# A change to a kernel

A Trainium2 kernel in Tile. Each change is traced through the code before it is run; then its result is given, and at the end why.

## The inputs

From the reference program:

~~~python
D_MODEL = 4096
BATCH = 1
SEQ = 256
DEPTH = 1
H_A = 16
QK_NOPE = 128
QK_ROPE = 64
QK_DIM_A = QK_NOPE + QK_ROPE
V_DIM_A = 128
Q_LORA = 1024
KV_LORA = 512
ROPE_THETA = 10000.0
H_B = 16
HEAD_DIM_B = 128
IDX_HEADS = 32
IDX_DIM = 64
TOPK_MAX = 256
N_BUCKETS = 32
MAX_DISTANCE = 128
Q_BLOCK = 128
EPS = 1e-6
WIDTH_A = H_A * V_DIM_A
WIDTH_B = H_B * HEAD_DIM_B
COL_SIZES = [
    Q_LORA,
    KV_LORA,
    QK_ROPE,
    H_B * HEAD_DIM_B,
    HEAD_DIM_B,
    HEAD_DIM_B,
    IDX_HEADS * IDX_DIM,
    IDX_DIM,
    IDX_HEADS,
    WIDTH_A,
    WIDTH_B,
    D_MODEL,
    D_MODEL,
]
IN_COLS = int(sum(COL_SIZES))
SPLIT_POINTS = [int(v) for v in np.cumsum(COL_SIZES)[:-1]]
kernel_name = "hybrid_mla_dsa_gated_merge"
_drawn_inputs = setup_inputs
def setup_inputs(seed: int = 0) -> dict:
    key = jax.random.key(seed)
    ks = jax.random.split(key, 20)
    f32 = jnp.float32
    nrm = lambda k, shape, fan: jax.random.normal(k, shape, f32) * (fan ** -0.5)
    gain = lambda k, n: 1.0 + 0.05 * jax.random.normal(k, (n,), f32)
    x = jax.random.normal(ks[0], (BATCH, SEQ, D_MODEL), f32)
    offset = jax.random.randint(ks[1], (BATCH, 1), 0, 1024, dtype=jnp.int32)
    positions = offset + jnp.arange(SEQ, dtype=jnp.int32)[None, :]
    return {
        "x": x,
        "positions": positions,
        "g_pre": gain(ks[2], D_MODEL),
        "w_in": nrm(ks[3], (D_MODEL, IN_COLS), D_MODEL),
        "g_q_lat": gain(ks[4], Q_LORA),
        "g_kv_lat": gain(ks[5], KV_LORA),
        "w_uq": nrm(ks[6], (Q_LORA, H_A * QK_DIM_A), Q_LORA),
        "w_ukv": nrm(ks[7], (KV_LORA, H_A * (QK_NOPE + V_DIM_A)), KV_LORA),
        "g_qn_a": gain(ks[8], QK_DIM_A),
        "g_kn_a": gain(ks[9], QK_DIM_A),
        "g_qn_b": gain(ks[10], HEAD_DIM_B),
        "g_kn_b": gain(ks[11], HEAD_DIM_B),
        "t5_bias": 0.5 * jax.random.normal(ks[12], (N_BUCKETS, H_B), f32),
        "p_a": nrm(ks[13], (WIDTH_A, D_MODEL), WIDTH_A),
        "p_b": nrm(ks[14], (WIDTH_B, D_MODEL), WIDTH_B),
        "w_o": nrm(ks[15], (D_MODEL, D_MODEL), D_MODEL),
    }
def setup_inputs(seed=0):
    import zlib
    import numpy as np
    out = dict(_drawn_inputs(seed))
    spreads = {}
    factors = {'g_pre': 3.266,
     'g_q_lat': 8.0,
     'g_kv_lat': 8.0,
     'g_qn_a': 8.0,
     'g_kn_a': 8.0,
     'g_qn_b': 8.0,
     'g_kn_b': 8.0,
     't5_bias': 3.109}
    for name, (base, spread) in spreads.items():
        noise = np.random.default_rng([zlib.crc32(name.encode()), seed]).standard_normal(out[name].shape)
        drawn = base * np.exp(spread * noise) if base else spread * noise
        out[name] = __import__('jax').numpy.asarray(drawn.astype(out[name].dtype))
    for name, factor in factors.items():
        out[name] = (out[name] * factor).astype(out[name].dtype)
    return out
~~~

## The kernel

This version passes the check below. Parts that the changes do not touch are left out, as marked.

~~~python
from collections import deque
from contextlib import ExitStack
import concourse.bass as bass
import concourse.tile as tile
from concourse import mybir
from concourse._compat import with_exitstack
from concourse.masks import make_identity
F32 = mybir.dt.float32
F32R = mybir.dt.float32r
BF16 = mybir.dt.bfloat16
I32 = mybir.dt.int32
AF = mybir.ActivationFunctionType
# ... lines 13 to 15 left out
P = 128
S = 256
D = 4096
KT = D // P
# ... lines 20 to 29 left out
C_GA, C_GB, C_MA, C_MB = 6048, 8096, 10144, 14240
@with_exitstack
def kernel_body(ctx: ExitStack, tc: tile.TileContext, x, positions, g_pre, w_in, g_q_lat,
                               g_kv_lat, w_uq, w_ukv, g_qn_a, g_kn_a, g_qn_b, g_kn_b, t5_bias, p_a, p_b,
                               w_o, cst, out):
    nc = tc.nc
    xf = x[0]
    of = out[0]
    cp = ctx.enter_context(tc.tile_pool(name="consts", bufs=1))
    ident = cp.tile([P, P], F32, name="ident")
    r = cp.tile([P, 2], F32, name="r")
    cp.tile([P, (-(nc.sbuf_base + 2 * 32 + P * 4) % 512) // 4], F32, name="fill")
    big = ctx.enter_context(tc.tile_pool(name="big", bufs=1))
    rp = ctx.enter_context(tc.tile_pool(name="fill2", bufs=1, side="right"))
    rp.tile([P, 120], F32, name="fill2")
    st_stack = ExitStack()
    st = st_stack.enter_context(tc.tile_pool(name="stream", bufs=1, side="right"))
    wk_stack = ExitStack()
    cq = wk_stack.enter_context(tc.tile_pool(name="consts2", bufs=1))
    ps_acc = ctx.enter_context(tc.tile_pool(name="ps_acc", bufs=2, space=PSUM))
    ps_tr = ctx.enter_context(tc.tile_pool(name="ps_tr", bufs=2, space=PSUM))
    ps_at = ctx.enter_context(tc.tile_pool(name="ps_at", bufs=2, space=PSUM))
# ... lines 52 to 58 stand in the diff
            self.eng, self.fixed, self.rate, self.credit = eng, fixed, rate, 0.0
        def __getattr__(self, name):
            fn = getattr(self.eng, name)
            def call(*args, **kw):
                out = args[0] if args else kw["out"]
                size = out
                if name in ("tensor_reduce",):
                    size = args[1] if len(args) > 1 else kw["in_"]
                n = 1
                for v in size.shape[1:]:
                    n *= v
                self.credit -= self.fixed + n * self.rate
                return fn(*args, **kw)
            return call
    dve = Meter(nc.vector, 0.07, 1.0 / 960)
    act = Meter(nc.scalar, 0.2, 1.0 / 1400)
    def copy_scaled(dst, src, scale=None):
        if scale is None:
            act.copy(dst, src)
        else:
            act.activation(dst, src, AF.Copy, scale=scale)
    def split(hi, lo, src, g=None):
        copy_scaled(hi, src, g)
        if g is None:
            dve.tensor_tensor(lo, src, hi.bitcast(F32), op=ALU.subtract)
        else:
            dve.scalar_tensor_tensor(lo, src, g, hi.bitcast(F32), op0=ALU.mult, op1=ALU.subtract)
# ... lines 86 to 89 left out
    def split_stacked(t, src):
        for e in range(2):
            own, other = slice(64 * e, 64 * e + 64), slice(64 - 64 * e, 128 - 64 * e)
            act.copy(t[e][own], src[own])
            dve.tensor_tensor(t[e][other], src[own], t[e][own].bitcast(F32), op=ALU.subtract)
    def flat(t):
        return t.rearrange("p a t -> p (a t)")
# ... lines 97 to 106 left out
    held = {"acc": 0, "nat": 0}
    LIMIT = {"nat": 3, "s": 2, "pth": 2, "qth": 2, "o": 2, "sq": 1, "mts": 2}
    def acquire(what):
        while held.get(what, 0) >= LIMIT[what]:
            yield
        held[what] = held.get(what, 0) + 1
# ... lines 113 to 115 left out
    def spawn(gen, ready=None, lane="prep", space=1):
        pending.append((gen, ready, lane, space))
    def step(g):
        try:
            next(g)
# ... lines 121 to 123 left out
    def tick(share=(1.4, 1.6)):
        clock["t"] += 1
        for p in list(pending) if not clock["stalled"] else ():
            gen, ready, lane, space = p
            if clock["t"] >= lanes.get(lane, 0) and (ready is None or ready()):
                pending.remove(p)
                active.append(gen)
# ... lines 131 to 134 left out
        for g in list(active):
# ... lines 136 to 138 left out
            if not step(g):
                active.remove(g)
    def idle():
        while len(active) > 1 or pending:
            yield
    def drain():
        while active or pending:
# ... lines 146 to 148 left out
    def stream(stat, w, segs, done, pre=None, each=None, now=True):
        spec = (stat, w, segs, done, pre, each)
# ... lines 151 to 154 left out
    LOOK_SPLIT, LOOK_LO, LOOK_DMA = 2, 2, 6
    def run_streams():
        units = plan
        raws, his, los = {}, {}, {}
        n = len(units)
        def dma(i):
            if i >= n or i in raws:
                return
            (_, w, segs, *_), u = units[i]
            raw = raws[i] = st.tile([P, 2, 512], F32, name="raw", bufs=4)
            for k0, k1 in ((0, 1), (1, 2)) if i == 0 else ((0, 2),):
                o = 0
                for c0, wd in segs:
                    nc.sync.dma_start(
                        raw[:, k0:k1, o:o + wd],
                        w[(u * 2 + k0) * P:(u * 2 + k1) * P, c0:c0 + wd].rearrange("(k p) c -> p k c", p=P))
# ... lines 171 to 173 left out
        def width(i):
            return sum(s[1] for s in units[i][0][2])
        def k_parts(i):
            return (slice(0, 1), slice(1, 2)) if i < 2 else (slice(0, 2),)
        def hi_part(i):
            if i >= n or i in his:
                return
            t = his[i] = st.tile([P, 2, 512], F32R, name="hi", bufs=LOOK_SPLIT + 1)
            for ks in k_parts(i):
                nc.scalar.copy(t[:, ks, :width(i)], raws[i][:, ks, :width(i)])
        def lo_part(i):
# ... lines 185 to 187 left out
            t = los[i] = st.tile([P, 2, 512], F32R, name="lo", bufs=LOOK_LO + 1)
            for ks in k_parts(i):
                nc.vector.tensor_tensor(t[:, ks, :wd], raws[i][:, ks, :wd], his[i][:, ks, :wd].bitcast(F32),
                                        op=ALU.subtract)
            raws[i] = None
# ... lines 193 to 199 left out
        h0 = his[0] = st.tile([P, 2, 512], F32R, name="hi", bufs=LOOK_SPLIT + 1)
        l0 = los[0] = st.tile([P, 2, 512], F32R, name="lo", bufs=LOOK_LO + 1)
        def load_g():
# ... lines 203 to 206 left out
            nc.vector.tensor_copy(h0[:, 0, :], raws[0][:, 0, :])
        x_half(0, load_g)
        nc.scalar.copy(h0[:, 1, :], raws[0][:, 1, :])
        for kk in range(2):
            nc.vector.tensor_tensor(l0[:, kk, :], raws[0][:, kk, :], h0[:, kk, :].bitcast(F32), op=ALU.subtract)
# ... lines 212 to 219 left out
        for i, (spec, u) in enumerate(units):
            stat, w, segs, done, pre, each = spec
            if u == 0:
                if pre is not None:
                    pre()
                while held["acc"] >= 2:
# ... lines 226 to 228 left out
                accs[id(spec)] = [acc[:, 0], acc[:, 1]], acc
            accm, acc = accs[id(spec)]
# ... lines 231 to 239 left out
            for kk in range(2):
                k = 2 * u + kk
                xh, xl = stat[1](k)
                if i == 0:
                    for m in range(2):
                        ms = slice(m * P, (m + 1) * P)
                        nc.tensor.matmul(accm[m][:, :wd], xh[:, ms], his[0][:, kk, :wd], start=k == 0, stop=False)
                        nc.tensor.matmul(accm[m][:, :wd], xl[:, ms], his[0][:, kk, :wd], start=False, stop=False)
# ... lines 248 to 251 left out
                    for m in range(2):
                        ms = slice(m * P, (m + 1) * P)
                        nc.tensor.matmul(accm[m][:, :wd], xh[:, ms], los[0][:, kk, :wd], start=False, stop=False)
                else:
                    for m in range(2):
                        ms = slice(m * P, (m + 1) * P)
                        mm3(accm[m][:, :wd], xh[:, ms], xl[:, ms], his[i][:, kk, :wd], los[i][:, kk, :wd],
                            k == 0, k == nk - 1)
                if kk == 0:
                    if each is not None:
# ... lines 262 to 264 left out
            if k == nk - 1:
                active.insert(0, done(acc))
    zeros = cq.tile([P, 512], BF16, name="zeros")
    nc.vector.memset(zeros, 0.0)
    busy_bank = ps_at.tile([P, 2, S], F32, name="at")
    def keep_busy(n):
        for _ in range(n):
            nc.tensor.matmul(flat(busy_bank), zeros[:, :P], zeros, start=True, stop=True)
# ... lines 273 to 280 left out
    def rsqrt_mean(dst, ssum, n, n_el):
        dve.tensor_scalar(dst, ssum, 1.0 / n, EPS, op0=ALU.mult, op1=ALU.add)
        nc.gpsimd.tensor_tensor(dst, dst, nhalf[:, :n_el], op=ALU.pow)
# ... lines 284 to 295 left out
    wk = wk_stack.enter_context(tc.tile_pool(name="work", bufs=1))
    b_stack = ExitStack()
    bp = b_stack.enter_context(tc.tile_pool(name="bpool", bufs=1))
# ... lines 299 to 306 left out
    def split_blocks(hi, lo, k0, tr, g0, between=None):
        if between is not None:
            between()
        for a in range(2):
            copy_scaled(hi[:, k0 + a, :], tr[:, a * S:(a + 1) * S], gcol(g0 + a))
        for a in range(2):
            dve.scalar_tensor_tensor(lo[:, k0 + a, :], tr[:, a * S:(a + 1) * S], gcol(g0 + a),
                                     hi[:, k0 + a, :].bitcast(F32), op0=ALU.mult, op1=ALU.subtract)
    xth, xtl = [], []
    for c in range(8):
        xth.append(big.tile([P, 4, S], F32R, name=f"h{c}"))
        xtl.append(big.tile([P, 4, S], F32R, name=f"l{c}"))
    stat_x = (KT, lambda k: (xth[k // 4][:, k % 4, :], xtl[k // 4][:, k % 4, :]))
    xnat = {}
    def x_dma(c, part=None):
# ... lines 322 to 325 left out
        b0, b1 = (0, 512) if part is None else (256 * part, 256 * part + 256)
# ... lines 327 to 357 left out
    def x_dma_consts():
        g2 = wk.tile([P, 2, S], F32, name="s", bufs=2)[:16, 0, :P]
        nc.gpsimd.dma_start(cst_sb, cst)
        nc.gpsimd.dma_start(g2[0:8, :], g_q_lat.rearrange("(k p) -> k p", p=P))
        nc.gpsimd.dma_start(g2[8:12, :], g_kv_lat.rearrange("(k p) -> k p", p=P))
        for i, g in ((12, g_qn_b), (13, g_kn_b), (14, g_qn_a), (15, g_kn_a)):
            nc.gpsimd.dma_start(g2[i:i + 1, :], g[None, 0:P])
# ... lines 365 to 369 left out
        for s4 in range(4):
# ... lines 371 to 374 left out
        def later():
# ... lines 376 to 445 left out
    def rope(dst, src, tab):
        tmp = wk.tile([P, 2, 2, 64], F32, name="ropetmp")
        if len(src.shape) == 3:
            tmp = tmp[:, :, 0, :]
            lo, hi = (slice(None), slice(None), slice(0, 32)), (slice(None), slice(None), slice(32, 64))
        else:
            lo = (slice(None), slice(None), slice(None), slice(0, 32))
            hi = (slice(None), slice(None), slice(None), slice(32, 64))
# ... lines 454 to 456 left out
        dve.tensor_tensor(dst, dst, tmp, op=ALU.add)
    def prep_rope():
        ang = bp.tile([P, 2, 32], F32, name="ang")
        t1 = bp.tile([P, 2, 32], F32, name="rt1")
        t2 = bp.tile([P, 2, 32], F32, name="rt2")
        sn = bp.tile([P, 2, 32], F32, name="sn")
        cs = bp.tile([P, 2, 32], F32, name="cs")
# ... lines 464 to 473 left out
        act.activation(t2, ang, AF.Sin, bias=zero1, scale=0.5)
        act.activation(cs, t1, AF.Sin, bias=zero1)
        yield
        dve.scalar_tensor_tensor(sn, t2, 2.0, cs, op0=ALU.mult, op1=ALU.mult)
        dve.scalar_tensor_tensor(t1, t2, -2.0, t2, op0=ALU.mult, op1=ALU.mult)
        dve.tensor_scalar(cs, t1, 1.0, None, op0=ALU.add)
        for m in range(2):
            for gi, tab, reps in ((0, rope_q, 2), (1, rope_k, 1)):
                g1, g2 = grot[:, gi, 0:32], grot[:, gi, 32:64]
# ... lines 483 to 492 left out
    def t5():
# ... lines 494 to 514 left out
        for g4 in range(16):
# ... lines 516 to 525 left out
            for m in range(2):
                dst = bias[:, m].rearrange("p h (b g) -> p b h g", b=4)
# ... lines 528 to 533 left out
    def evac(acc, width, scale):
        dst = yield from get_nat()
# ... lines 536 to 552 left out
        lg = ps_at.tile([P, 2, S], F32, name="at")
# ... lines 554 to 567 left out
    def done_qi(j):
        def done(acc):
# ... lines 570 to 585 left out
    def topk():
        yield
        for _ in range(TOPK // 8):
# ... lines 589 to 593 left out
        dve.tensor_scalar(score, score, -2.0e38, NEG, op0=ALU.is_gt, op1=ALU.mult)
        dve.tensor_tensor(score, score, cm, op=ALU.add)
        for h4 in range(4):
            for m in range(2):
                yield
                dst = bias[:, m, h4 * 4:(h4 + 1) * 4, :]
                dve.tensor_tensor(dst, dst, score[:, m, None, :].to_broadcast([P, 4, S]), op=ALU.add)
            state["masked"] = h4
    def softmax_pv(s, nmx, sign, vh, vl, o_dst):
# ... lines 603 to 608 left out
        for m in range(2):
            dve.tensor_scalar(s[:, m, :], s[:, m, :], sm[:, m:m + 1], None, op0=ALU.mult)
# ... lines 611 to 615 left out
        split(flat(ph), flat(pl), transpose4(lambda sc, m: s[:, m, sc * P:(sc + 1) * P]))
# ... lines 617 to 619 left out
        pv = ps_at.tile([P, 2, S], F32, name="at")
        for sc in range(2):
            mm3(pv[:, 0, :], vh[:, sc, :], vl[:, sc, :], ph[:, sc, :], pl[:, sc, :], sc == 0, sc == 1)
        release("pth")
        act.copy(o_dst, pv[:, 0, :])
# ... lines 625 to 630 left out
    def b_prep(qn, cell, j):
# ... lines 632 to 635 left out
        dve.tensor_reduce(rq, sq.rearrange("p m (h d) -> p m h d", d=P), axis=AX.X, op=ALU.add)
# ... lines 637 to 640 left out
        for hp in range(2):
            yield from acquire("qth")
            qh, ql = q_pair_tiles()
            split(flat(qh), flat(ql), transpose4(lambda a, m: qn[:, m, (hp * 2 + a) * P:(hp * 2 + a + 1) * P]),
                  gcol(G_QB))
            if hp == 0:
                dve.tensor_scalar(rq, rq, P ** -0.5, None, op0=ALU.mult)
# ... lines 648 to 652 left out
    def b_head(cell, j, hh):
# ... lines 654 to 659 left out
        lg = ps_at.tile([P, 2, S], F32, name="at")
        for m in range(2):
            ms = slice(m * P, (m + 1) * P)
# ... lines 663 to 666 left out
        for m in range(2):
            dve.scalar_tensor_tensor(s[:, m, :], lg[:, m, :], cell["rq"][:, m, hh:hh + 1], bias[:, m, h, :],
                                           op0=ALU.mult, op1=ALU.add)
# ... lines 670 to 676 left out
    def done_qb(j):
        def done(acc):
# ... lines 679 to 683 left out
            for hh in range(4):
                spawn(b_head(cell, j, hh), lane="head", space=3,
                      ready=lambda hh=hh: hh // 2 in cell and state.get("masked", -1) == 3)
            yield
        return done
    def chunk_qb(j):
        stream(stat_x, w_in, [(C_QB + 512 * j, 512)], done_qb(j))
    def gate(br, j, now=True):
        c0 = (C_GA if br == "a" else C_GB) + 512 * j
        def post(sg):
            gos = []
            for hp in range(2):
# ... lines 696 to 698 left out
                gos.append(go)
            yield
            yield
            for hp in range(2):
# ... lines 703 to 709 left out
                dve.tensor_tensor(go, tr, o, op=ALU.mult)
                h0 = 4 * j + 2 * hp
                nc.gpsimd.dma_start(go_d[0 if br == "a" else 1][:, h0:h0 + 2, :], go)
# ... lines 713 to 717 left out
        def done(acc):
# ... lines 719 to 722 left out
            for m in range(2):
                dve.scalar_tensor_tensor(sg[:, m, :], acc[:, m, :], r[:, m:m + 1], sg[:, m, :],
                                         op0=ALU.mult, op1=ALU.mult)
# ... lines 726 to 728 left out
        return stream(stat_x, w_in, [(c0, 512)], done, now=now)
# ... lines 730 to 732 left out
    def open_a():
        b_stack.close()
        A["stack"] = ExitStack()
        ap = A["ap"] = A["stack"].enter_context(tc.tile_pool(name="apool", bufs=1))
# ... lines 737 to 742 left out
    def latent(cn, i, dsth, dstl, k0, g0):
# ... lines 744 to 754 left out
        if i == 1:
            dve.tensor_tensor(A["r2"], A["ssl"][:, :, 0], A["ssl"][:, :, 1], op=ALU.add)
# ... lines 757 to 759 left out
    def done_latent(i):
        def done(acc):
# ... lines 762 to 768 left out
        return done
    stream(stat_x, w_in, [(C_CQ, 512)], done_latent(0))
    stream(stat_x, w_in, [(C_CQ + 512, 512)], done_latent(1))
    stream(stat_x, w_in, [(C_CKV, 512)], done_latent(2))
    stat_q = (8, lambda k: (A["cqh"][:, k, :], A["cql"][:, k, :]))
    stat_k = (4, lambda k: (A["ckh"][:, k, :], A["ckl"][:, k, :]))
    def a_q(qn, cell):
# ... lines 776 to 782 left out
        split(flat(qh), flat(ql), transpose4(lambda a, m: q4[:, m, a, 0:P]), gcol(G_QA))
# ... lines 784 to 788 left out
        dve.tensor_reduce(rq, sq[:, :, :384].rearrange("p m (h d) -> p m h d", d=192), axis=AX.X, op=ALU.add)
# ... lines 790 to 799 left out
        dve.tensor_scalar(rq, rq, -(192.0 ** -0.5), None, op0=ALU.mult)
        cell["rq"] = rq
        cell["q"] = (qh, ql, qre)
    def a_k(kn, cell, pr):
# ... lines 804 to 811 left out
        dve.tensor_reduce(rk, sq4, axis=AX.X, op=ALU.add)
        release("sq")
        dve.tensor_tensor(rk, rk, sskr[:, :, None].to_broadcast([P, 2, 2]), op=ALU.add)
# ... lines 815 to 818 left out
        split(vh, vl, kv4[:, :, :, P:])
# ... lines 820 to 830 left out
        while pr > 0 and ("a", 2 * pr - 1) not in started:
# ... lines 832 to 834 left out
        split(flat(kth), flat(ktl), transpose4(lambda a, m: knn[:, m, a, :]), gcol(G_KA))
# ... lines 836 to 838 left out
        split(flat(krh), flat(krl), transpose4(lambda a, m: krp[:, m, a].rearrange("p r d -> p (r d)")))
        cell["k"] = (kth, ktl, krh, krl)
        cell["v"] = (vh, vl)
    def a_head(cell, pr, a):
# ... lines 843 to 850 left out
        lg = ps_at.tile([P, 2, S], F32, name="at")
        for m in range(2):
            ms = slice(m * P, (m + 1) * P)
# ... lines 854 to 858 left out
        started.add(("a", 2 * pr + a))
        s = f32_tile()
        nmx = wk.tile([P, 2], F32, name="nmx", bufs=4)
        for m in range(2):
            dve.tensor_tensor_reduce(out=s[:, m, :], in0=lg[:, m, :], in1=cm[:, m, :],
                                     scale=cell["rq"][:, m, a:a + 1], scalar=3.0e38, op0=ALU.add, op1=ALU.min,
# ... lines 865 to 875 left out
            spawn(a_k(kn, cell, pr), ready=lambda: pr == 0 or ("a", 2 * pr - 1) in o_done)
            for a in range(2):
                spawn(a_head(cell, pr, a), lane="head", space=3,
                      ready=lambda: "q" in cell and "k" in cell)
            yield
        return (stream(stat_q, w_uq, [(384 * pr, 384)], done_q, now=False),
                stream(stat_k, w_ukv, [(512 * pr, 512)], done_k, now=False))
    started = set()
    q0, k0 = pair(0)
    plan += q0 + k0
    for pr, (br, j) in enumerate((("b", 0), ("b", 1), ("a", 0), ("b", 2), ("a", 1), ("b", 3), ("a", 2)), 1):
        g = gate(br, j, now=False)
        qu, ku = pair(pr)
        c1, c2 = GCUT
        plan += g[:c1] + qu + g[c1:c2] + ku + g[c2:]
    gate("a", 3)
# ... lines 892 to 897 stand in the diff
        A["stack"].close()
        wk_stack.close()
        F["px"] = ctx.enter_context(tc.tile_pool(name="sumpool", bufs=1))
        F["pa"] = ctx.enter_context(tc.tile_pool(name="wide", bufs=1))
    def split_w(hi, lo, src):
        nc.scalar.copy(hi, src)
# ... lines 904 to 913 stand in the diff
    def a_sums(sums, a):
        v = nc.vector.tensor_tensor
        a11, a21, a12, a22 = (a[:, :, q, :] for q in range(4))
        s1, s2, s4 = (sums[:, :, q, :] for q in range(3))
        v(s1, a21, a22, op=ALU.add)
        v(a21, a21, a11, op=ALU.subtract)
        v(s2, s1, a11, op=ALU.subtract)
        v(s4, a12, s2, op=ALU.subtract)
    def pair_of(q, p):
        return flat(F[q][p // 2][:, 2 * (p % 2):2 * (p % 2) + 2, :])
    def pack(ps, t, tiles=None):
        n = len(ps)
        a = t[:, 0:512 * n].rearrange("p (c q t) -> p c q t", c=n, q=4)
        sums = t[:, 512 * n:896 * n].rearrange("p (c q t) -> p c q t", c=n, q=3)
        hl = {q: [pair_of(q, p) for p in ps] for q in "hl"}
        for i in range(n):
# ... lines 930 to 936 stand in the diff
        for i in range(n):
            nc.vector.tensor_tensor(hl["l"][i][:, P:2 * P], a[:, i, 1, :], hl["h"][i][:, P:2 * P].bitcast(F32),
                                    op=ALU.subtract)
        nc.vector.tensor_tensor(xl, sums, xh.bitcast(F32), op=ALU.subtract)
    def wraw():
        return F["pa"].tile([P, 4, 512], F32, name="wraw", bufs=3)
    def out_sig(d, sg, b):
        nc.gpsimd.dma_start(sig_d[d][:, 512 * b:512 * b + 512].rearrange("(m p) c -> p m c", p=P), sg)
    def done_ma(b):
        def done(acc):
            if b == 0:
                yield from idle()
                open_wide()
            sg = wraw()[:, 0:2, :]
            for m in range(2):
                nc.scalar.activation(sg[:, m, :], acc[:, m, :], AF.Sigmoid, scale=r[:, m:m + 1])
# ... lines 953 to 955 left out
        return done
    def each_pack(u):
        cc = {4: 0, 10: 1, 1: 2, 7: 3}.get(u)
        if cc is not None:
            pack((4 * cc, 4 * cc + 2), flat(wraw()))
    for b in range(2):
        units_b = stream(stat_x, w_in, [(C_MA + 512 * b, 512)], done_ma(b), each=each_pack if b else None, now=False)
        plan += units_b[::2] + units_b[1::2]
    sched = []
    def block(w, c0, order, end, npairs=16, base=0, sets="cs"):
        seq = [(u[0], int(u[1:])) if isinstance(u, str) else u for u in order]
        b = {"w": w, "c0": c0, "end": end, "base": base, "sets": sets, "on": set(), "c": None, "s": None, "ev": None}
        prods = [i for i, u in enumerate(seq) if u[0] in "sp"]
        last_s = max([i for i in prods if seq[i][0] == "s"], default=None)
        for i, (kind, p) in enumerate(seq):
            sched.append({"kind": kind, "p": p, "b": b if kind in "sp" else None, "last_s": i == last_s,
                          "last": i == prods[-1], "at": prods.index(i) if i in prods else None})
    def bank_set(which):
        if which == "c":
            tr = [bank() for _ in range(2)]
            at = [flat(ps_at.tile([P, 2, S], F32, name="at")) for _ in range(2)]
            return [tr[0], tr[1], at[0], at[1]]
        t = [ps_acc.tile([P, 2, 512], F32, name="acc") for _ in range(2)]
        return [t[0][:, 0], t[0][:, 1], t[1][:, 0], t[1][:, 1]]
    def banks_c(b):
        if b["c"] is None:
            b["c"] = dict(zip(QUARTERS, bank_set(b["sets"][0])))
        return b["c"]
    def banks_s(b):
        if b["s"] is None:
            b["s"] = dict(zip(("p1", "p7", "p5", "p6"), bank_set(b["sets"][1])))
        return b["s"]
# ... lines 988 to 1004 stand in the diff
            row = (2 * p + kk) * P
            nc.sync.dma_start(flat(t[:, 2 * q:2 * q + 2, :]), b["w"][row:row + P, b["c0"]:b["c0"] + 1024])
    def new_a(c):
# ... lines 1008 to 1047 stand in the diff
                nc.vector.tensor_tensor(lo, src, hi.bitcast(F32), op=ALU.subtract)
            return
        raw = raws[i]
        if kind == "s":
            t = tops[i] = wsum()
            v = nc.vector.tensor_tensor
            v(t[:, 0:2, :], raw[:, 3, None, :].to_broadcast([P, 2, 512]), raw[:, 1:3, :], op=ALU.subtract)
            v(t[:, 2, :], raw[:, 1, :], t[:, 1, :], op=ALU.subtract)
            v(raw[:, 3, :], raw[:, 0, :], t[:, 2, :], op=ALU.subtract)
        h = his[i] = F["pa"].tile([P, 4, 512], F32R, name="whi", bufs=3)
        l = los[i] = F["pa"].tile([P, 4, 512], F32R, name="wlo", bufs=3)
# ... lines 1059 to 1066 stand in the diff
        new = id(o) not in b["on"]
        b["on"].add(id(o))
        mm3(o, ah, al, bh, bl, new, stop)
    def unit_s(i, u):
        b = u["b"]
        p = b["base"] + u["p"]
        h, l = pair_of("h", p), pair_of("l", p)
        xh, xl = SUMS[p]
        bh, bl, th, tl = his[i], los[i], hits[i], lots[i]
        sb = banks_s(b)
        def q(t, j):
            return t[:, j * P:(j + 1) * P]
        end = u["last_s"]
        product(b, sb["p5"], q(xh, 0), q(xl, 0), th[:, 1, :], tl[:, 1, :], end)
        product(b, sb["p6"], q(xh, 1), q(xl, 1), th[:, 2, :], tl[:, 2, :], end)
        product(b, sb["p7"], q(h, 1), q(l, 1), th[:, 0, :], tl[:, 0, :], end)
        product(b, sb["p1"], q(h, 0), q(l, 0), bh[:, 2, :], bl[:, 2, :], end)
        cb = banks_c(b)
        product(b, cb[0, 0], q(h, 2), q(l, 2), bh[:, 0, :], bl[:, 0, :], False)
        product(b, cb[0, 1], q(xh, 2), q(xl, 2), bh[:, 1, :], bl[:, 1, :], False)
        product(b, cb[1, 0], q(h, 3), q(l, 3), bh[:, 3, :], bl[:, 3, :], False)
    def unit_p(i, u, after=None):
        b = u["b"]
        cb = banks_c(b)
        for m, h in QUARTERS:
            for kk in range(2):
                k = 2 * (b["base"] + u["p"]) + kk
                ah, al = F["h"][k // 4][:, k % 4, m * P:(m + 1) * P], F["l"][k // 4][:, k % 4, m * P:(m + 1) * P]
# ... lines 1095 to 1104 stand in the diff
        v(e[0, 1], s["p6"], e[0, 0], op=ALU.add)
        v(e[1, 0], s["p7"], e[0, 1], op=ALU.add)
        v(e[0, 1], s["p5"], e[0, 1], op=ALU.add)
        v(e[1, 1], s["p5"], e[1, 0], op=ALU.add)
    def sum_late(b, m, h, cs=slice(0, 512)):
        e = b["ev"][m, h]
# ... lines 1111 to 1117 stand in the diff
    def end_sig(d, c0):
        def end(b):
            def finish(m):
                for h in range(2):
                    e = b["ev"][m, h]
                    nc.scalar.activation(e, e, AF.Sigmoid, scale=r[:, m:m + 1])
                    nc.gpsimd.dma_start(sig_d[d][m * P:(m + 1) * P, c0 + 512 * h:c0 + 512 * h + 512], e)
            later.append((2, lambda: join(b, 1)))
            later.append((3, lambda: finish(0)))
            later.append((5, lambda: finish(1)))
        return end
    mixed = "p3 p5 s0 s1 p7 s2 s4 p9 s6 p11 s8 s10 p13 s12 s14 p15".split()
    gates = [(1, 0)] + [(d, cb) for cb in range(1, 4) for d in range(2)]
    for n, (d, cb) in enumerate(gates):
        order = mixed
        if n == 0:
            order = "p1 p3 s0 k1 p5 s2 p7 s4 p9 s6 p11 s8 s10 p13 s12 s14 p15".split()
        if n == len(gates) - 1:
# ... lines 1136 to 1180 stand in the diff
        nc.gpsimd.dma_start(b["ev"][m, h], at_out(xf, b["c0"], m, h), accum_op=ALU.add)
    def end_out(b):
        def finish():
            for q in QUARTERS:
                add_x(b, *q)
            for q in QUARTERS:
                nc.gpsimd.dma_start(at_out(of, b["c0"], *q), b["ev"][q])
        later.append((2, lambda: join(b, 1)))
        later.append((3, finish))
# ... lines 1190 to 1196 stand in the diff
            order = "p3 p5 s0 s1 p7 s2 s4 p9 s6 s8 p11 s10 s12 s14 p13 p15".split()
        block(w_o, 1024 * cb, order, end_out if cb < 3 else None, sets=("sc", "cs")[cb % 2])
    def on_unit(u):
# ... lines 1200 to 1240 stand in the diff
                    sums_early(b)
                    if b["end"] is None:
                        for q in QUARTERS:
                            add_x(b, *q)
            elif u["kind"] == "p" and u["last"] and b["end"] is None:
                def after(m, h):
                    for q in range(2) if (m, h) == (1, 1) else (None,):
                        cs = slice(0, 512) if q is None else slice(256 * q, 256 * q + 256)
# ... lines 1249 to 1255 stand in the diff
            if b is not None and u["last"] and b["end"] is not None:
                b["end"](b)
            for d in (raws, tops, los, hits, lots):
                d.pop(i, None)
    def pre(*fs):
        def go():
            for f, i in fs:
                f(i)
        return go
    at_end[-5] = pre((raw_dma, 0))
    at_end[-3] = pre((raw_dma, 1))
    at_end[-2] = pre((prep, 0))
    at_end[-1] = pre((raw_dma, 2), (prep, 1))
    ctx.enter_context(tc.manual_schedule())
    run_streams()
    drain()
    st_stack.close()
    run_wide()
def _constants():
# ... lines 1275 to 1277 left out
    for b in range(N_BUCKETS):
        if b == 0:
            thr[b] = -1.0e9
        elif b < half:
# ... lines 1282 to 1289 left out
_INS = ["x", "positions", "g_pre", "w_in", "g_q_lat", "g_kv_lat", "w_uq", "w_ukv", "g_qn_a", "g_kn_a",
        "g_qn_b", "g_kn_b", "t5_bias", "p_a", "p_b", "w_o"]
def kernel(**inputs):
# ... lines 1293 to 1300 left out
    for name, a in feeds:
        arrays[f"in_{name}"] = a
        args.append(nc.dram_tensor(f"in_{name}", a.shape, _mybir.dt.from_np(a.dtype), kind="ExternalInput").ap())
    o = nc.dram_tensor("out_0", (1, S, D), F32, kind="ExternalOutput").ap()
# ... lines 1305 to 1308 left out
~~~

## The check

Each version is built for the chip and then run in the instruction-level simulator with its race detector on. The run must end, and the outputs must be finite and agree with the reference within bounds. A version can fail by a data race, a semaphore race, a deadlock, NaN or inf, wrong values, a read of memory that it has not written, or a refusal by the build. The simulator fills memory that was never written with NaN and refuses most reads of bytes that still belong to an earlier tile. Tile gives a tile its slot at its first write; tiles of one tag take their slots in the order in which the code first writes them, while other ready work may be reordered; a deadlock over slots is found when the kernel is built.

## Change 1, to the kernel above

~~~diff
--- before.py
+++ after.py
@@ -52,7 +52,8 @@
     dp = ctx.enter_context(tc.tile_pool(name="scratch", bufs=1, space=bass.MemoryType.DRAM))
     ob_d = dp.tile([P, NH, S], F32, name="ob_d")
     go_d = [dp.tile([P, NH, S], F32, name=f"go_d{i}") for i in range(2)]
-    mt_d = dp.tile([P, KT, S], F32, name="mt_d")
+    mt_d = [dp.tile([P, KT, S], F32R, name=f"mt_d{i}") for i in range(2)]
+    ms_d = [dp.tile([P, 9, 3, P], F32R, name=f"ms_d{i}") for i in range(2)]
     sig_d = [dp.tile([S, D], F32, name=f"sig_d{i}") for i in range(2)]
     class Meter:
         def __init__(self, eng, fixed, rate):
@@ -892,6 +893,7 @@
     F = {"h": xth, "l": xtl}
     SUMS = {}
     EXTRA = 1
+    PACKED_HEADS = (6, 10, 12, 14)
     QUARTERS = [(m, h) for m in range(2) for h in range(2)]
     wide_stack = ExitStack()
     def open_wide():
@@ -904,10 +906,9 @@
         nc.vector.tensor_tensor(lo, src, hi.bitcast(F32), op=ALU.subtract)
     def wsum():
         return F["pa"].tile([P, 3, 512], F32, name="wsum")
-    def sum_tiles(ps):
-        name = 8 if EXTRA in ps else ps[0] // 4
-        pool = F["px" if name < 8 else "py"]
-        hl = [pool.tile([P, len(ps), 3, P], F32R, name=f"{q}{name}") for q in ("xh", "xl")]
+    def sum_tiles(g):
+        ps = (4 * g, 4 * g + 2) if g < 4 else (EXTRA,)
+        hl = [F["px" if g < 4 else "py"].tile([P, len(ps), 3, P], F32R, name=f"{q}{g}") for q in ("xh", "xl")]
         for i, p in enumerate(ps):
             SUMS[p] = flat(hl[0][:, i]), flat(hl[1][:, i])
         return hl
@@ -930,7 +931,7 @@
             nc.vector.tensor_tensor(t[:, 512 * i:512 * i + 512], hl["h"][i].bitcast(F32), hl["l"][i].bitcast(F32),
                                     op=ALU.add)
         a_sums(sums, a)
-        xh, xl = sum_tiles(ps) if tiles is None else tiles
+        xh, xl = tiles or sum_tiles(4 if EXTRA in ps else ps[0] // 4)
         for i in range(n):
             nc.scalar.copy(hl["h"][i][:, P:2 * P], a[:, i, 1, :])
         nc.scalar.copy(xh, sums)
@@ -988,17 +989,14 @@
     raws, tops, his, los, hits, lots = {}, {}, {}, {}, {}, {}
     asked = set()
     def raw_dma(i):
-        if i >= len(sched) or i in asked:
+        if i >= len(sched) or i in asked or sched[i]["kind"] not in "spg":
             return
         asked.add(i)
         u = sched[i]
         kind, p, b = u["kind"], u["p"], u["b"]
-        if kind not in "spgm":
-            return
         t = raws[i] = wraw()
-        if kind in "gm":
-            src = go_d[p // 2][:, 8 * (p % 2):8 * (p % 2) + 8, :] if kind == "g" else mt_d[:, 8 * p:8 * p + 8, :]
-            nc.sync.dma_start(flat(t), src.rearrange("p k t -> p (k t)"))
+        if kind == "g":
+            nc.sync.dma_start(flat(t), flat(go_d[p // 2][:, 8 * (p % 2):8 * (p % 2) + 8, :]))
             return
         for kk in range(2):
             q = 1 - kk if kind == "s" else kk
@@ -1008,40 +1006,51 @@
         F["h"][c] = big.tile([P, 4, S], F32R, name=f"h{c}")
         F["l"][c] = big.tile([P, 4, S], F32R, name=f"l{c}")
         return F["h"][c], F["l"][c]
-    def sum_parts():
-        return [F["pb"].tile([P, 3, 512], F32R, name=q, bufs=F["nsum"]) for q in ("whs", "wls")]
+    def tail_set():
+        return F["pb"].tile([P, 6, 512], F32R, name="set1")
+    def sum_parts(b):
+        F["nset"] = 1 - F.get("nset", 1)
+        if F["nset"] and b["w"] is not p_a and b["w"] is not p_b:
+            t = tail_set()
+            return t[:, 0:3], t[:, 3:6]
+        F["nset"] = 0
+        return [F["pb"].tile([P, 3, 512], F32R, name=f"set0{q}") for q in "hl"]
+    def branch_set():
+        if "set" not in F:
+            F["set"] = tail_set()
+        return F["set"]
+    def misc():
+        return branch_set()[:, 0:4].bitcast(F32)
+    def evc():
+        return F["pb"].tile([P, 512], F32, name="evc", bufs=2)
+    def quarter_tiles():
+        return [evc(), evc()] + [branch_set()[:, i].bitcast(F32) for i in (4, 5)]
     def prep(i):
         if i >= len(sched) or i in his:
             return
         u = sched[i]
         kind, p = u["kind"], u["p"]
         his[i] = None
-        if kind == "t":
+        if kind in "tl":
             return
         if kind == "k":
             pack((p,), flat(wsum()), F.pop("late", None))
             return
-        if kind in "gm":
-            raw = flat(raws[i])
+        if kind in "gd":
+            raw = flat(raws[i]) if kind == "g" else flat(misc())
             hl = [new_a(2 * p + q) for q in range(2)]
             parts = [(flat(hl[q][0]), flat(hl[q][1]), raw[:, 1024 * q:1024 * q + 1024]) for q in range(2)]
-            if kind == "m" or p % 2:
-                n = 1 if (kind, p) == ("m", 3) else 2
-                ps = (4 * p, 4 * p + 2)
-                w = flat(wsum())
-                rc = raw.rearrange("p (c q t) -> p c q t", c=2, q=8)
-                xh, xl = sum_tiles(ps)
-                if n == 1:
+            ps = [q for q in range(2) if 4 * p + 2 * q in (PACKED_HEADS if kind == "g" else (12,))]
+            if ps:
+                n, c = len(ps), slice(ps[0], ps[-1] + 1)
+                xh, xl = sum_tiles(p)
+                if kind == "d":
                     F["late"] = xh[:, 1:2], xl[:, 1:2]
-                todo = [(w[:, 0:384 * n], rc[:, 0:n, 0:4], xh[:, 0:n], xl[:, 0:n])]
-                if kind == "m" and EXTRA // 4 == p:
-                    i = EXTRA % 4 // 2
-                    eh, el = sum_tiles((EXTRA,))
-                    todo.append((w[:, 768:1152], rc[:, i:i + 1, 4:8], eh, el))
-                for t, a, eh, el in todo:
-                    sums = t.rearrange("p (c q t) -> p c q t", q=3, t=P)
-                    a_sums(sums, a)
-                    parts.insert(0, (eh, el, sums))
+                w = flat(wsum())[:, 0:384 * n]
+                a_sums(w.rearrange("p (c q t) -> p c q t", q=3, t=P),
+                       raw.rearrange("p (c q t) -> p c q t", c=2, q=8)[:, c, 0:4])
+                parts.insert(0, (xh[:, c].rearrange("p c q t -> p (c q t)"),
+                                 xl[:, c].rearrange("p c q t -> p (c q t)"), w))
             for hi, _, src in parts:
                 nc.scalar.copy(hi, src)
             for hi, lo, src in parts:
@@ -1059,8 +1068,7 @@
         n = 3 if kind == "s" else 4
         split_w(h[:, :n, :], l[:, :n, :], raw[:, :n, :])
         if kind == "s":
-            ht, lt = sum_parts()
-            hits[i], lots[i] = ht, lt
+            ht, lt = hits[i], lots[i] = sum_parts(u["b"])
             split_w(ht, lt, t)
             split_w(h[:, 3, :], l[:, 3, :], raw[:, 3, :])
     def product(b, o, ah, al, bh, bl, stop):
@@ -1095,10 +1103,10 @@
                 product(b, cb[m, h], ah, al, his[i][:, 2 * kk + h, :], los[i][:, 2 * kk + h, :], u["last"] and kk == 1)
             if after is not None:
                 after(m, h)
-    def ev_tiles(name="ev"):
-        return {q: F["pb"].tile([P, 512], F32, name=f"{name}{i}") for i, q in enumerate(QUARTERS)}
+    def ev_tiles():
+        return [F["pb"].tile([P, 512], F32, name=f"ev{i}") for i in range(4)]
     def sums_early(b):
-        e = b["ev"] = ev_tiles("ew" if b["w"] is p_b else "ev")
+        e = b["ev"] = dict(zip(QUARTERS, quarter_tiles() if b["w"] is p_b else ev_tiles()))
         s = b["s"]
         v = nc.vector.tensor_tensor
         nc.scalar.copy(e[0, 0], s["p1"])
@@ -1111,7 +1119,11 @@
         nc.vector.tensor_tensor(e[:, cs], b["c"][m, h][:, cs], e[:, cs], op=ALU.add)
     def join(b, m):
         for h in range(2):
-            t = F["pb"].tile([P, 512], F32, name="evc", bufs=2)
+            if b["w"] is p_a:
+                t = F["px"].tile([P, 2, 3, P], F32R, name="xh0" if h == 0 else "xl0")
+                t = t.rearrange("p c q t -> p (c q t)")[:, 0:512].bitcast(F32)
+            else:
+                t = evc()
             nc.scalar.copy(t, b["c"][m, h])
             nc.gpsimd.dma_start(b["ev"][m, h], t, accum_op=ALU.add)
     later = []
@@ -1136,45 +1148,84 @@
             order = mixed[:15] + ["g0", "p15"]
         block(w_in, (C_MA, C_MB)[d] + 1024 * cb, order, end_sig(d, 1024 * cb), sets=("cs", "sc")[n % 2])
     def load_sig(d, cb):
-        t = F["sig"] = F["pb"].tile([P, 4, 512], F32, name="misc")
-        for m in range(2):
-            nc.gpsimd.dma_start(flat(t[:, 2 * m:2 * m + 2, :]), sig_d[d][m * P:(m + 1) * P, 1024 * cb:1024 * cb + 1024])
-    def end_branch(b):
+        for m in range(2):
+            nc.gpsimd.dma_start(flat(misc()[:, 2 * m:2 * m + 2, :]),
+                                sig_d[d][m * P:(m + 1) * P, 1024 * cb:1024 * cb + 1024])
+    def times_sig(e, m):
+        for h in range(2):
+            nc.vector.tensor_tensor(e[m, h], e[m, h], misc()[:, 2 * m + h, :], op=ALU.mult)
+    def end_pa(b):
+        def finish(m):
+            times_sig(b["ev"], m)
+            if m == 1:
+                load_sig(1, b["c0"] // 1024)
+        F["merged"] = b["ev"]
+        later.append((2, lambda: join(b, 1)))
+        later.append((3, lambda: finish(0)))
+        later.append((5, lambda: finish(1)))
+    def end_pb(b):
         def finish():
-            for m, h in QUARTERS:
-                nc.vector.tensor_tensor(e[m, h], e[m, h], F["sig"][:, 2 * m + h, :], op=ALU.mult)
-                if b["w"] is p_b:
+            for m in range(2):
+                times_sig(b["ev"], m)
+                for h in range(2):
                     a = F["merged"][m, h]
-                    nc.vector.tensor_tensor(a, a, e[m, h], op=ALU.add)
-            if b["w"] is p_a:
-                F["merged"] = e
-        e = b["ev"]
+                    nc.vector.tensor_tensor(a, a, b["ev"][m, h], op=ALU.add)
         for q in QUARTERS:
             sum_late(b, *q)
         later.append((1, finish))
     def transpose_merged(cb):
         banks = bank_set("c")
         e = F["merged"]
-        t = F["pb"].tile([P, 4, 512], F32, name="misc")
+        dst = quarter_tiles() if cb < 3 else [misc()[:, j, :] for j in range(4)]
         for j2 in range(4):
             for a in range(2):
                 for m in range(2):
                     j = 2 * j2 + a
                     nc.tensor.transpose(banks[j2][:, a * S + m * P:a * S + (m + 1) * P],
                                         e[m, j // 4][:, (j % 4) * P:(j % 4 + 1) * P], ident)
-            nc.scalar.copy(t[:, j2, :], banks[j2])
-        nc.gpsimd.dma_start(mt_d[:, 8 * cb:8 * cb + 8, :].rearrange("p k t -> p (k t)"), flat(t))
+            nc.scalar.copy(dst[j2], banks[j2])
+        if cb < 3:
+            later.append((1, lambda: keep_merged(cb, dst)))
+    def keep_merged(cb, raw):
+        hi, lo = branch_set()[:, 0:4], [t.bitcast(F32R) for t in raw]
+        hls = [(cb, sum_tiles(0))]
+        packed = [(0, hls[0][1], 0), (2, hls[0][1], 1)]
+        if EXTRA // 4 == cb:
+            hls.append((4, sum_tiles(4)))
+            packed.append((EXTRA % 4, hls[1][1], 0))
+        for j, (_, xl), i in packed:
+            a_sums(xl[:, i:i + 1].bitcast(F32), raw[j].rearrange("p (c q t) -> p c q t", c=1, q=4))
+        js = sorted(range(4), key=lambda j: any(j == p[0] for p in packed))
+        for j in js:
+            nc.scalar.copy(hi[:, j], raw[j])
+        for _, (xh, xl) in hls:
+            nc.scalar.copy(xh, xl.bitcast(F32))
+        for j in js:
+            nc.vector.tensor_tensor(lo[j], raw[j], hi[:, j].bitcast(F32), op=ALU.subtract)
+        for _, (xh, xl) in hls:
+            nc.vector.tensor_tensor(xl, xl.bitcast(F32), xh.bitcast(F32), op=ALU.subtract)
+        nc.gpsimd.dma_start(flat(mt_d[0][:, 8 * cb:8 * cb + 8, :]), flat(hi))
+        for j in range(4):
+            nc.gpsimd.dma_start(flat(mt_d[1][:, 8 * cb + 2 * j:8 * cb + 2 * j + 2, :]), lo[j])
+        for g, hl in hls:
+            for q, t in enumerate(hl):
+                nc.gpsimd.dma_start(ms_d[q][:, 2 * g:2 * g + t.shape[1]], t)
+    def load_merged(c):
+        for q, t in enumerate(new_a(c)):
+            nc.gpsimd.dma_start(flat(t), flat(mt_d[q][:, 4 * c:4 * c + 4, :]))
+        for g in {0: (0, 4), 2: (1,), 4: (2,)}.get(c, ()):
+            for q, t in enumerate(sum_tiles(g)):
+                nc.gpsimd.dma_start(t, ms_d[q][:, 2 * g:2 * g + t.shape[1]])
     for cb in range(4):
-        oa = f"p0 p1 p2 t{cb - 1} p3 s4 p5 s6 p7".split()
-        ob = "p0 p1 p2 s4 p3 s6 p5 p7".split()
+        oa = f"p0 p1 p2 t{cb - 1} p3 p4 p5 s6 p7".split()
+        ob = "p0 p1 s2 p3 s4 p5 s6 p7".split()
         if cb == 0:
-            oa = "p0 p1 g1 p2 p3 p5 g2 s4 s6 p7".split()
-            ob = "p0 p1 g3 p2 p3 s4 p5 s6 p7".split()
+            oa = "p0 p1 g1 p2 p3 g2 p4 p5 g3 s6 p7".split()
         elif cb == 3:
-            oa = "p0 p1 p2 t2 p3 s4 p5 m0 s6 p7".split()
-            ob = "p0 p1 p2 s4 p3 m1 p5 s6 p7".split()
-        block(p_a, 1024 * cb, oa, end_branch, sets="sc")
-        block(p_b, 1024 * cb, ob, end_branch, base=8, sets="cs")
+            oa = "p0 p1 p2 t2 p3 p4 p5 l1 s6 p7".split()
+            ob = "p0 l2 p1 l3 s2 p3 l0 s4 l4 p5 l5 s6 p7".split()
+        block(p_a, 1024 * cb, oa, end_pa, sets="sc")
+        block(p_b, 1024 * cb, ob, end_pb, base=8, sets="cs")
     def at_out(ap, c0, m, h):
         return ap[m * P:(m + 1) * P, c0 + 512 * h:c0 + 512 * h + 512]
     def add_x(b, m, h):
@@ -1190,7 +1241,7 @@
     for cb in range(4):
         order = mixed
         if cb == 0:
-            order = "p3 p5 t3 p7 m2 p9 s0 s1 p11 s2 s4 m3 p13 s6 s8 p14 s10 s12 p15".split()
+            order = "p3 p5 t3 p7 p9 d3 s0 s1 p11 s2 s4 p13 s6 s8 p14 s10 s12 p15".split()
         elif cb == 1:
             order = mixed[:4] + ["k14"] + mixed[4:]
         elif cb == 3:
@@ -1200,41 +1251,32 @@
         b = u["b"]
         if b["w"] is p_a and u["at"] == 6:
             load_sig(0, b["c0"] // 1024)
-        if b["w"] is p_b and u["at"] == 2:
-            load_sig(1, b["c0"] // 1024)
-    def open_pb(n):
-        if n:
-            F["pbs"].close()
-        else:
-            F["py"] = ctx.enter_context(tc.tile_pool(name="sumpool2", bufs=1, side="right"))
-        F["pbs"] = ctx.enter_context(ExitStack())
-        F["pb"] = F["pbs"].enter_context(tc.tile_pool(name=f"wide2{n}", bufs=1, side="right"))
-        F["nsum"] = 1 if n == 1 else 2
-        if n == 1:
-            sum_parts(), ev_tiles("ev"), ev_tiles("ew")
     def run_wide():
-        open_pb(0)
-        first = {id(w): next(i for i, u in enumerate(sched) if u["b"] is not None and u["b"]["w"] is w)
-                 for w in (p_a, w_o)}
+        F["py"] = ctx.enter_context(tc.tile_pool(name="sumpool2", bufs=1, side="right"))
+        F["pb"] = ctx.enter_context(tc.tile_pool(name="wide2", bufs=1, side="right"))
+        units = [i for i, u in enumerate(sched) if u["b"] is not None]
+        loads = [i for i, u in enumerate(sched) if u["kind"] in "spg"]
+        done = 1
         for i, u in enumerate(sched):
             b = u["b"]
-            if i == first[id(p_a)] + 5:
-                open_pb(1)
-            if i == first[id(w_o)] + 4:
-                open_pb(2)
             if b is not None:
                 on_unit(u)
-            prep(i + 2)
-            for j in range(3, 6):
-                raw_dma(i + j)
-            for n, f in list(later):
-                later.remove((n, f))
-                if n > 1:
-                    later.append((n - 1, f))
-                else:
-                    f()
+                upto = next((j for j in units if j > i and sum(i < k <= j for k in units) == 2), len(sched) - 1)
+                while done < upto:
+                    done += 1
+                    prep(done)
+                for j in [j for j in loads if j > done][:3]:
+                    raw_dma(j)
+                for n, f in list(later):
+                    later.remove((n, f))
+                    if n > 1:
+                        later.append((n - 1, f))
+                    else:
+                        f()
             if u["kind"] == "t":
                 transpose_merged(u["p"])
+            elif u["kind"] == "l":
+                load_merged(u["p"])
             elif u["kind"] == "s":
                 unit_s(i, u)
                 if u["last_s"]:
@@ -1249,7 +1291,7 @@
                         sum_late(b, m, h, cs)
                         nc.sync.dma_start(at_out(of, b["c0"], m, h)[:, cs], b["ev"][m, h][:, cs])
                 unit_p(i, u, after)
-            elif u["kind"] == "p" and u["last"] and b["w"] in (w_in, w_o):
+            elif u["kind"] == "p" and u["last"] and b["w"] is not p_b:
                 unit_p(i, u, lambda m, h, b=b: join(b, 0) if (m, h) == (0, 1) else None)
             elif u["kind"] == "p":
                 unit_p(i, u)
~~~

### Trace

1. Hunks in order.
- `mt_d` becomes an F32R hi/lo pair; `ms_d` [P,9,3,P] is new.
- `PACKED_HEADS = (6,10,12,14)`.
- `sum_tiles(g)`: tags xh/xl 0..3 in px, 4 in py; `pack` follows.
- `raw_dma` serves kinds s, p, g only.
- Tags `set1` ([P,6,512]), `set0h`, `set0l`; `misc` and `quarter_tiles` are views of one `set1` tile plus `evc`; kinds d, l.
- `sum_parts(b)`; `sums_early` takes `quarter_tiles` for p_b.
- `join` for p_a stages in tags xh0/xl0.
- `end_pa`, `end_pb`, `keep_merged`, `load_merged`, new orders.
- w_o block 0 uses d3.
- One `wide2` pool; lookahead and `later` count product units only.
- p_a's last unit calls `join(b, 0)`.

2. Space per partition. `wide2`: set1 12 KiB, set0h+set0l 12, evc 4, ev0..3 8, total 36 KiB. The old first pool held whs/wls 24 + ev 8 + evc 4 = 36 KiB. xh4/xl4 match the old xh8/xl8 at 1.5 KiB each. No growth.

3. Lookahead. First gate: p1 p3 s0 k1 p5. With `done = 1`, i=0 preps index 2; i=1 preps k1 and p5, after unit p1 has read pair 1 unmodified. One step preps at most two loads (g plus a unit), and three were requested earlier, so `raws[i]` exists. Each new `wraw` follows a prep that freed one of 3 slots; `whi` holds units i, i+1, i+2 in 3 slots.

4. g units. g0 is prepped at s12 of the last gate and replaces chunks 0,1 (pairs 0–3), already read. g1 comes at p_a p0, g2 at p2, g3 at p4, all after p15 of w_in. `ps` gives g0 none, g1 [1] (pair 6), g2 [1] (pair 10), g3 [0,1] (12, 14). The s units are p_a s6 and p_b s2, s4, s6 with base 8: pairs 6, 10, 12, 14. The unwritten halves SUMS[4] and SUMS[8] have no reader, since p4 and p_b p0 are plain units.

5. Can single-slot `set0` deadlock in p_b? At s2, `prep(s4)` writes a new set0 that needs the matmuls of s2 to finish. Those need s2's operands, prepped at p0, and the acc banks, which are p_a's c banks. `join(b, 1)` with count 2 runs at p_b p1, so its ACT copies precede the blocked write. `finish(0)` queues behind it but feeds no s2 matmul. The same holds at s4 for s6, and no cycle forms.

6. Lifetime of `F["set"]`. It is first written by `load_sig(0, 0)` at p_a s6 (`at == 6`), long after the last w_in reader of tag set1. Per block:
- `times_sig` m=0 at p_b s2, m=1 at s4, then `load_sig(1)`.
- `sums_early` at s6 writes columns 4, 5 and two evc tiles.
- `end_pb` finish runs at the next p0.
- t writes `quarter_tiles` after p2.
- `keep_merged` at p3 writes columns 0:4 and sends them out.
- `load_sig(0)` at s6 overwrites them, a write-after-read on one tile that Tile tracks.

Every read has a write before it.

7. Handover to w_o. `nset` is 0 after p_b, so s0 takes `tail_set()`. Does it arrive while `misc()` is still needed? Finish runs at p3, t3 writes `misc()[:, j]` after p5, and at p7 `upto` is s0: the `while` preps d3, then s0. d3 is the last access of `F["set"]`, so the slot frees in order. s1 takes set0, s2 set1; in block 3, s14 is prepped at s10 and waits only on matmuls whose operands are ready.

8. Tags xh0/xl0. The sequence is the w_in sums, `join(b,0)` at p_a p7, `join(b,1)` at p_b p1, `sum_tiles(0)` in `keep_merged` at the next p_a p3, and so on. In block 3, l0 stands after p_b p3, behind the last join. Each holder's reader is a DMA issued right after its writes. The staging view is 512 of 768 elements, F32 into the F32 `ev` by a GpSimd accumulate DMA, the queue that the Trainium skill, "DMA: Bandwidth & Descriptors", requires for it. `b["ev"]` exists from s6, and m=0 is joined before `finish(0)`.

9. `keep_merged` values. `raw[j]` holds k-tiles 2j, 2j+1, which is pair 4cb+j in four quarters. `a_sums` writes sums into `xl` as F32 and alters a21 in place for j=0, 2, and j=1 when cb=0. Then `xh` is rounded from `xl`, and `xl -= xh`, `lo = raw - hi` run in place on identical ranges. Both halves of `xl` are written (i=0,1). `ms_d` rows: 0:2, 2:4, 4:6, and 8:9 for g=4, inside 9. `mt_d` rows 8cb:8cb+8 match `flat(hi)` at 2048 elements; each `lo[j]` fills 512.

10. Legality of the F32R DMAs. The same page says a float32r destination always casts and casting belongs to GpSimd. All `mt_d`, `ms_d` and `load_merged` transfers are on `nc.gpsimd`, and the values were already rounded by ACT or DVE writes. No new GpSimd or DMA operand is in PSUM.

11. `load_merged` timing.
- l1 after p_a p5: pairs 2,3 already read.
- l2, l3 in p_b: pairs 4–7 and SUMS[6] are finished.
- l0: rows 0:4, sums 0 and 4, written by `keep_merged(0)`.
- l4 after s4: pairs 8,9 and SUMS[10] are finished; rows 16:20 come from `keep_merged(2)` at p_a p3 of block 3.
- l5 after p5: pairs 10,11 are finished.

Chunks 6,7 come from d3, before s12 and p13. d3 packs only pair 12; p14 runs plain in block 0, and k14, prepped at s0 of block 1, fills `F["late"]` before s14.

12. PSUM and ev. `transpose_merged` takes tr/at after `sum_late` freed p_b's c banks, and its ACT copies free them before s6 claims them. `F["merged"]` in ev0..3 is read by t before the next `sums_early`. With `open_pb` gone, the slot releases of steps 5–8 carry the ordering. `bank`, `mm3` and the manual scheduler's treatment of step 5 are not printed.

13. Weighing. No certain fault was found. The riskiest new access is w_o's s0 taking `set1` while `misc()` holds merged block 3, closed by d3 standing before s0 in the `while done < upto` loop. Residual risk is a builder check on mixed F32/F32R views or a slot wait. The version is expected to pass.

Verdict before the run: it passes the check (chance of passing: 80 in 100).

### Result

The version passed the check.

## Why change 1 passed

A near version deadlocked:

~~~text
DeadlockException: Deadlock detected!
Tile xh2_15522 (needed by I-15523, InstTensorCopy from kernel.py::1127) is waiting for a slot of tag 'xh2' (without tag= or offset=, a tile's tag is its name) of pool 'sumpool' (bufs=1); all of that tag's slots are held by xh2_15282.
Tile wraw_15554 (needed by I-15555, InstDMACopy from kernel.py::1004) is waiting for a slot of tag 'wraw' (without tag= or offset=, a tile's tag is its name) of pool 'wide' (bufs=3); all of that tag's slots are held by wraw_15432, wraw_15466, wraw_15507.
If the tiles on a line above must be live at the same time, raise bufs= for their tag or give some of them another tag.
[cut]
~~~

From that version to this one (the hunks that bear on the fault; one other is left out):

~~~diff
--- before.py
+++ after.py
@@ -1121,5 +1121,5 @@
         for h in range(2):
             if b["w"] is p_a:
-                t = F["px"].tile([P, 2, 3, P], F32R, name="xh2" if h == 0 else "xl2")
+                t = F["px"].tile([P, 2, 3, P], F32R, name="xh0" if h == 0 else "xl0")
                 t = t.rearrange("p c q t -> p (c q t)")[:, 0:512].bitcast(F32)
             else:
@@ -1224,6 +1223,6 @@
             oa = "p0 p1 g1 p2 p3 g2 p4 p5 g3 s6 p7".split()
         elif cb == 3:
-            oa = "p0 p1 p2 t2 p3 l0 p4 l1 p5 s6 p7".split()
-            ob = "p0 l2 p1 l3 s2 p3 l4 s4 l5 p5 s6 p7".split()
+            oa = "p0 p1 p2 t2 p3 p4 p5 l1 s6 p7".split()
+            ob = "p0 l2 p1 l3 s2 p3 l0 s4 l4 p5 l5 s6 p7".split()
         block(p_a, 1024 * cb, oa, end_pa, sets="sc")
         block(p_b, 1024 * cb, ob, end_pb, base=8, sets="cs")
~~~

The tightest place is the staging tile in `join` for p_a, which borrows a single-slot tag of `sumpool`. Rule, from the code and the message: with `bufs=1` a new tile waits until the holder's last reader has run.

The near version staged in `"xh2"`/`"xl2"`. That tag is taken by `sum_tiles(p)` at g2 for `SUMS[10]`, which p_b's s2 (base 8) reads in all four column blocks. `join(b, 0)` at p_a p7 stands before the first of them. The message shows it: xh2_15522 waits for the slot held by xh2_15282, by the write order of that tag the g2 tile. The waiting copy, line 1127 by the count of the printed hunks, is `nc.scalar.copy(t, b["c"][m, h])`; the ScalarE splits behind it never release `wraw`, which explains the second line. The build found this, so no program resulted.

`name="xh0" if h == 0 else "xl0"` avoids it. For g0, `4 * p + 2 * q` is 0 or 2, neither in `PACKED_HEADS`, so tag 0 holds no branch sums; `keep_merged` holds it only until its DMA to `ms_d`. The other long holder is `load_merged(0)`, whose sums live through w_o. `l0` moved to `"s2 p3 l0"` in p_b, behind the last `join(b, 1)` at p_b p1. Leaving it in p_a with tag 0 would repeat the cycle (not run).

On a chip. No chip run of this version is shown, and a pass in the simulator leaves that open.

The trace in hindsight. The forecast was right. Steps 4 and 8 decided it: g0 packs no pair, and l0 follows the last join.

Step 8 is false in "Each holder's reader is a DMA issued right after its writes": the w_in sums and the l0 tiles are read by s-unit matmuls; the claim holds for the join and `keep_merged` tiles.

Step 13 ranked `set1` riskiest; the near run points to the staging tag. Step 12 rested on the unprinted `bank` and `mm3`; step 2 compared pools without a total for all of SBUF. The pass settles, for build and simulator only, the mixed F32/F32R views, the space and the step 5 slot waits.

To carry over. When a change borrows a `bufs=1` tag as scratch, list every tile of that tag in write order with its last reader across all loop trips, and check that each last reader is issued before the next tile's first write, or at least depends on nothing that queues behind that write.
